# Rescheduling of the layer mixer and of the split norms: fold, convolution and decayed-query placement, tile shares, second-part reciprocal, low and middle matmul order behind a norm

A Trainium2 kernel in raw Bass, reviewed for correctness before it was run.

## The reference

~~~python
import jax, jax.numpy as jnp
from jax import lax
import numpy as np
D_MODEL = 1024
BATCH = 1
SEQ = 512
DEPTH = 2
GRID_W = 64
CTX_LEN = 256
MIX_WIDTH = D_MODEL
RET_WIDTH = MIX_WIDTH // 2
RET_HEADS = 8
RET_HEAD_DIM = RET_WIDTH // RET_HEADS
FOURIER_WIDTH = MIX_WIDTH // 4
FOURIER_GROUPS = 4
CONV_WIDTH = MIX_WIDTH // 4
CONV_GROUPS = 4
CHUNK = 128
ROPE_BASE = 10000.0
FFN_HIDDEN = ((8 * D_MODEL // 3 + 127) // 128) * 128
EPS = 1e-6
Q0 = 0
K0 = Q0 + RET_WIDTH
V0 = K0 + RET_WIDTH
G0 = V0 + RET_WIDTH
F0 = G0 + RET_WIDTH
CB0 = F0 + FOURIER_WIDTH
CC0 = CB0 + CONV_WIDTH
CH0 = CC0 + CONV_WIDTH
IN_WIDTH = CH0 + CONV_WIDTH
kernel_name = 'hybrid_retention_fourier_shortconv_dit'
def rmsnorm(x, g=None):
    xf = x.astype(jnp.float32)
    y = xf * lax.rsqrt(jnp.mean(xf * xf, axis=-1, keepdims=True) + EPS)
    if g is not None:
        y = y * g.astype(jnp.float32)
    return y.astype(x.dtype)
def dwconv3(x, w):
    xp = jnp.pad(x, ((0, 0), (1, 1), (0, 0)))
    return xp[:, :-2] * w[0] + xp[:, 1:-1] * w[1] + xp[:, 2:] * w[2]
def axial_rope(T):
    rows = T // GRID_W
    row = jnp.repeat(jnp.arange(rows, dtype=jnp.float32), GRID_W)
    col = jnp.tile(jnp.arange(GRID_W, dtype=jnp.float32), rows)
    n_freq = RET_HEAD_DIM // 4
    freq = ROPE_BASE ** (-jnp.arange(n_freq, dtype=jnp.float32) / n_freq)
    ang = jnp.concatenate([row[:, None] * freq, col[:, None] * freq], axis=-1)
    return jnp.cos(ang)[None, :, None, :], jnp.sin(ang)[None, :, None, :]
def apply_rope(t, cos, sin):
    half = t.shape[-1] // 2
    t1, t2 = t[..., :half], t[..., half:]
    return jnp.concatenate([t1 * cos - t2 * sin, t1 * sin + t2 * cos], axis=-1)
def _to_chunks(t):
    B, T, H, d = t.shape
    return t.reshape(B, T // CHUNK, CHUNK, H, d)
def _state_decay(log_decay):
    i = jnp.arange(CHUNK, dtype=jnp.float32)
    zeta = jnp.exp(log_decay[:, None] * (CHUNK - 1.0 - i))
    return zeta, jnp.exp(log_decay * CHUNK)
def _chunk_states(kc, vc, log_decay, init):
    zeta, chunk_decay = _state_decay(log_decay)
    u = jnp.einsum('bnjhd,hj,bnjhe->nbhde', kc, zeta, vc)
    def step(state, u_n):
        return chunk_decay[None, :, None, None] * state + u_n, state
    final, prev = lax.scan(step, init, u)
    return prev, final
def retention_scan(q, k, v, log_decay, init):
    B, T, H, d = q.shape
    i = jnp.arange(CHUNK, dtype=jnp.float32)
    diff = i[:, None] - i[None, :]
    intra = jnp.where(diff >= 0, jnp.exp(log_decay[:, None, None] * jnp.maximum(diff, 0.0)), 0.0)
    xi = jnp.exp(log_decay[:, None] * (i + 1.0))
    qc, kc, vc = _to_chunks(q), _to_chunks(k), _to_chunks(v)
    scores = jnp.einsum('bnihd,bnjhd->bnhij', qc, kc) * intra
    o_intra = jnp.einsum('bnhij,bnjhe->bnihe', scores, vc)
    prev, final = _chunk_states(kc, vc, log_decay, init)
    o_cross = jnp.einsum('bnihd,hi,nbhde->bnihe', qc, xi, prev)
    return (o_intra + o_cross).reshape(B, T, H, d), final
def fourier_mix(f):
    B, T, Cf = f.shape
    fg = f.astype(jnp.float32).reshape(B, T, FOURIER_GROUPS, Cf // FOURIER_GROUPS)
    out = jnp.fft.fft2(fg, axes=(1, 3), norm='ortho').real
    return out.reshape(B, T, Cf).astype(f.dtype)
def _heads(a, B, T):
    return a.astype(jnp.float32).reshape(B, T, RET_HEADS, RET_HEAD_DIM)
def token_mixers(p, log_decay_f, log_decay_b, init_f, init_b, conv_w, rope):
    B, T, _ = p.shape
    q = _heads(p[..., Q0:K0], B, T)
    k = _heads(p[..., K0:V0], B, T) * RET_HEAD_DIM ** -0.5
    v = _heads(p[..., V0:G0], B, T)
    if rope is not None:
        cos, sin = rope
        q = apply_rope(q, cos, sin)
        k = apply_rope(k, cos, sin)
    o_f, s_f = retention_scan(q, k, v, log_decay_f, init_f)
    o_b, s_b = retention_scan(q[:, ::-1], k[:, ::-1], v[:, ::-1], log_decay_b, init_b)
    o = o_f + o_b[:, ::-1]
    o = o * lax.rsqrt(jnp.mean(o * o, axis=-1, keepdims=True) + EPS)
    ret = o.reshape(B, T, RET_WIDTH).astype(p.dtype) * jax.nn.silu(p[..., G0:F0])
    four = fourier_mix(p[..., F0:CB0])
    conv = p[..., CB0:CC0] * dwconv3(p[..., CC0:CH0] * p[..., CH0:IN_WIDTH], conv_w)
    return jnp.concatenate([ret, four, conv], axis=-1), s_f, s_b
def conv_ffn(h, w_up, w_conv, w_down):
    u = dwconv3(h @ w_up, w_conv)
    val, gate = jnp.split(u, 2, axis=-1)
    return (val * jax.nn.silu(gate)) @ w_down
def setup_inputs(seed: int = 0) -> dict:
    key = jax.random.key(seed)
    ks = jax.random.split(key, 14)
    f32 = jnp.float32
    def nrm(k, shape, scale):
        return jax.random.normal(k, shape, f32) * scale
    base = np.log(2.0 ** (5.0 + np.arange(RET_HEADS)) - 1.0).astype(np.float32)
    return {
        'x': nrm(ks[0], (BATCH, SEQ, D_MODEL), 1.0),
        'c': nrm(ks[1], (BATCH, D_MODEL), 1.0),
        'ctx': nrm(ks[2], (BATCH, CTX_LEN, D_MODEL), 1.0),
        'c_ctx': nrm(ks[3], (D_MODEL,), 1.0),
        'w_mod': nrm(ks[4], (DEPTH, D_MODEL, 6 * D_MODEL), D_MODEL ** -0.5),
        'b_mod': nrm(ks[5], (DEPTH, 6 * D_MODEL), 0.02),
        'w_in': nrm(ks[6], (DEPTH, D_MODEL, IN_WIDTH), D_MODEL ** -0.5),
        'ret_decay_logit': jnp.asarray(base) + nrm(ks[7], (DEPTH, 2, RET_HEADS), 0.1),
        'mix_conv_w': nrm(ks[8], (DEPTH, 3, CONV_WIDTH), 3 ** -0.5),
        'w_out': nrm(ks[9], (DEPTH, MIX_WIDTH, D_MODEL), MIX_WIDTH ** -0.5),
        'ffn_w_up': nrm(ks[10], (DEPTH, D_MODEL, 2 * FFN_HIDDEN), D_MODEL ** -0.5),
        'ffn_conv_w': nrm(ks[11], (DEPTH, 3, 2 * FFN_HIDDEN), 3 ** -0.5),
        'ffn_w_down': nrm(ks[12], (DEPTH, FFN_HIDDEN, D_MODEL), FFN_HIDDEN ** -0.5),
        'final_norm_g': 1.0 + nrm(ks[13], (D_MODEL,), 0.05),
    }
def reference(x, c, ctx, c_ctx, w_mod, b_mod, w_in, ret_decay_logit, mix_conv_w, w_out,
              ffn_w_up, ffn_conv_w, ffn_w_down, final_norm_g):
    B, T, _ = x.shape
    Bc, Lc, _ = ctx.shape
    rope = axial_rope(T)
    zero_state = jnp.zeros((Bc, RET_HEADS, RET_HEAD_DIM, RET_HEAD_DIM), jnp.float32)
    silu_c = jax.nn.silu(c)
    silu_cc = jax.nn.silu(c_ctx)
    for l in range(DEPTH):
        last = l == DEPTH - 1
        sh1, sc1, g1, sh2, sc2, g2 = jnp.split((silu_c @ w_mod[l] + b_mod[l])[:, None, :], 6, axis=-1)
        csh1, csc1, cg1, csh2, csc2, cg2 = jnp.split(silu_cc @ w_mod[l] + b_mod[l], 6)
        log_decay = jax.nn.log_sigmoid(ret_decay_logit[l].astype(jnp.float32))
        hc = rmsnorm(ctx) * (1 + csc1) + csh1
        if last:
            kv = hc @ w_in[l][:, K0:G0]
            kc = _heads(kv[..., :RET_WIDTH], Bc, Lc) * RET_HEAD_DIM ** -0.5
            vc = _heads(kv[..., RET_WIDTH:], Bc, Lc)
            st_f = _chunk_states(_to_chunks(kc), _to_chunks(vc), log_decay[0], zero_state)[1]
            st_b = _chunk_states(_to_chunks(kc[:, ::-1]), _to_chunks(vc[:, ::-1]), log_decay[1], zero_state)[1]
        else:
            y_c, st_f, st_b = token_mixers(hc @ w_in[l], log_decay[0], log_decay[1],
                                           zero_state, zero_state, mix_conv_w[l], None)
        hx = rmsnorm(x) * (1 + sc1) + sh1
        y_x, _, _ = token_mixers(hx @ w_in[l], log_decay[0], log_decay[1],
                                 st_f, st_b, mix_conv_w[l], rope)
        x = x + g1 * (y_x @ w_out[l])
        x = x + g2 * conv_ffn(rmsnorm(x) * (1 + sc2) + sh2, ffn_w_up[l], ffn_conv_w[l], ffn_w_down[l])
        if not last:
            ctx = ctx + cg1 * (y_c @ w_out[l])
            ctx = ctx + cg2 * conv_ffn(rmsnorm(ctx) * (1 + csc2) + csh2, ffn_w_up[l], ffn_conv_w[l], ffn_w_down[l])
    return rmsnorm(x, final_norm_g)
_drawn_inputs = setup_inputs
def setup_inputs(seed=0):
    import zlib
    import numpy as np
    out = dict(_drawn_inputs(seed))
    spreads = {}
    factors = {}
    for name, (base, spread) in spreads.items():
        noise = np.random.default_rng([zlib.crc32(name.encode()), seed]).standard_normal(out[name].shape)
        drawn = base * np.exp(spread * noise) if base else spread * noise
        out[name] = __import__('jax').numpy.asarray(drawn.astype(out[name].dtype))
    for name, factor in factors.items():
        out[name] = (out[name] * factor).astype(out[name].dtype)
    return out
~~~

## The kernel before

This version passed the check below.

Parts that the change does not touch are left out, as marked.

~~~python
import concourse.bass as bass
from concourse import mybir
from concourse.alu_op_type import AluOpType as ALU
import numpy as np
P = 128
T, C = 512, 256
TC = T + C
D = 1024
KB = D // P
DEPTH = 2
H, HD = 8, 64
HB = H * HD // P
CH = 128
NLC, NCC = T // CH, C // CH
FB = 256 // P
FG = 64
HID = 2816
NHB = HID // P
GROUPS = [8, 7, 7]
HALF = TC // 2
BANK = 512
EPS = 1e-6
GRID_W = 64
ROPE_BASE = 10000.0
SH1, SC1, G1, SH2, SC2, G2 = range(6)
START_SLOTS = 6
CG = 32
def start_place(b):
    return b if b < START_SLOTS else b - START_SLOTS + 2
Y_ORDER = [6, 7, 0, 1, 2, 3, 4, 5]
NLF = NLC // 2
# ... lines 32 to 47 left out
PLAN = stream_plan()
K_SLABS, V_SLABS, Q_SLABS = [0, 1, 2, 4], [3, 5, 7, 9], [6, 8, 10, 11]
# ... lines 50 to 63 left out
def split_ready(s, half):
    if type(s) is int and s == 0:
        return 2 + 4 * half
    if type(s) is int and s == 1:
        return 4 + 4 * half
    return 4 * s + 2 + 2 * half
def pair_uses(s):
    return (s - sum(dft_slabs(l) for l in range(DEPTH) if PLAN[l, "dft"] < s)) // 2
MOD_ORDER = ([(0, k, b) for k in (SC1, SH1, G1, SH2, SC2, G2) for b in range(KB)]
             + [(1, k, b) for k in (SC1, SH1, G1, SH2, SC2, G2) for b in range(KB)])
MOD_START = 2 * KB
NORMS = ["n2_0", "n1_1", "n2_1", "final"]
def group_tokens(a, b):
    return (b - a) // (P // CG)
def norm_parts(name):
    return [(0, 0, T), (1, T, TC)] if name in NORMS[:2] else [(0, 0, C), (0, C, T)]
POOL_LOWS = ([5, 6, 7], [1, 3, 5])
POOL_LOWS_ALL = sum(len(ks) for ks in POOL_LOWS)
HIGH_LAG, LOW_LAG = 1, 6
SUMS_BEHIND, ROOTS_BEHIND = (0, 2), (0, 5)
SECOND_LAG = 3
NT = 5
SUMS_AT, ROOTS_AT = 5, 3
def pool_lows_before(name, part, k):
    return POOL_LOWS_ALL * NORMS.index(name) + part * len(POOL_LOWS[0]) + len([j for j in POOL_LOWS[part] if j < k])
def low_ready(norms, pool_low, name, part, k):
    if k in POOL_LOWS[part]:
        return pool_low, pool_lows_before(name, part, k) + 1
    first = part * (KB - len(POOL_LOWS[0]))
    return norms[name]["h_ready"], first + len([j for j in range(k + 1) if j not in POOL_LOWS[part]])
MODS_UNIT = [2, 2, 2, 2, 4, 4, 0, 0]
MODS_SLAB = {2: 2, 6: 2, 7: 2, 9: 2, 10: 2, 11: 2, 12: 2, 13: 2}
MODS_KVQ = sum(MODS_UNIT)
MODS_FIRST_OUT = [2, 2, 2, 2]
MODS_LAST = 2
MODS_AT = {PLAN[0, "up", g] + 2 * i + 1: 1 for g in (0, 1) for i in range(GROUPS[g])}
MODS_AT.update({PLAN[0, "up", 2] + 2 * i + 1: 1 for i in range(0, GROUPS[2], 2)})
MODS_AT.update({PLAN[0, "down", g] + j: n for g, pair in ((0, (2, 1)), (1, (2, 1)), (2, (2, 1)))
                for j in range(KB - 2 * (g == 2)) for n in (pair[j % 2],)})
EARLY_LOWS = KB - FB
HIGH_BEHIND = {0: [(0, 0)], 2: [(0, 1)], 3: [(1, 0), (1, 1)]}
def out_front(s):
    for l in range(DEPTH):
# ... lines 107 to 112 left out
VALUES_EARLY = 2
KEYS_EARLY = 4
MIXER_LEAD = KB
MIXER_TAIL = 4
STATE_SHARE = 2
MOD_KIND = [SC1, SH1, G1, SH2, SC2, G2]
# ... lines 119 to 122 left out
def retention_plan(l):
    c0, c1 = NLC, NLC + 1
    items = [("state", (c0, None, 4), (c1, None, 4)), ("state", (c1, 4, 0), (c0, 4, 3))]
    if l == 0:
        items += [("chunk", c0, T, slice(HD, P), 4), ("chunk", c1, T + CH, slice(0, HD), 4)]
    pairs = [("state", (c, c, c + 1), (NLC - 1 - c, NLC - 1 - c, NLC - 2 - c)) for c in range(NLC - 1)]
    chunk = [("chunk", c, c * CH, slice(0, P), c) for c in range(NLC)]
    return items + [pairs[0], pairs[1], chunk[1], pairs[2], chunk[2], chunk[0], chunk[3]]
def states_ready(n):
    return 2 * n - 1 if n else 0
def state_bank(n):
    return 2 if n == 2 else 3
def state_first(plan, i):
    return next((item[0] for item in plan[i + 1:] if item[0] in ("state", "roots")), None) == "state"
def query_directions(rows):
    return [d for d in range(2) if rows.start <= HD * d < rows.stop]
def mixer_plan(l):
    order = retention_plan(l)
    chunks = [item for item in order if item[0] == "chunk"]
    states = [item for item in order if item[0] == "state"]
    steps = [states[:2]]
    states = states[2:]
    if l:
        steps.append([states.pop(0)])
    for n, item in enumerate(chunks):
        if n == 0:
            steps.append([("scores",) + item[1:]] + ([states.pop(0)] if l else []))
        steps.append([("out",) + item[1:]] + ([states.pop(0)] if states else []))
        steps.append(([("scores",) + chunks[n + 1][1:]] if n + 1 < len(chunks) else []) + [("sums",) + item[1:]])
        steps.append([("roots",) + item[1:]])
    tiles = [("tile", phase, j, k) for phase, n in (("cch", 2 * FB), ("cbf", 2 * FB), ("g", HB))
             for j in range(n) for k in range(KB)]
    plan, used = tiles[:MIXER_LEAD], MIXER_LEAD
    spread, shares = len(tiles) - MIXER_LEAD - MIXER_TAIL, [STATE_SHARE if s[0][0] == "state" else 1 for s in steps]
    for n, step in enumerate(steps):
        upto = MIXER_LEAD + spread * sum(shares[:n + 1]) // sum(shares)
        plan += tiles[used:upto] + step
        used = upto
    half = MIXER_TAIL // 2
    return plan + tiles[used:used + half] + [("channels", 0), ("channels", 1)] + tiles[used + half:]
def build_program(nc, io):
    fp32, f32r = mybir.dt.float32, mybir.dt.float32r
    ACT = mybir.ActivationFunctionType
    top = [(nc.sbuf_base + 63) // 64 * 64]
    def at(name, shape, offset, dt=fp32):
        return nc.alloc_sbuf_tensor_at(name, shape, dt, offset=offset)
    def new(name, shape, dt=fp32):
        t = at(name, shape, top[0], dt)
        top[0] += (int(np.prod(shape[1:])) * 4 + 31) // 32 * 32
        return t
    x = new("x", [P, KB, TC])
    h_hi = new("h_hi", [P, KB, TC], f32r)
    h_lo = new("h_lo", [P, KB, TC], f32r)
    raw = [new(f"raw{i}", [P, 8 * P]) for i in range(2)]
    w_hi = [new(f"w_hi{i}", [P, 8 * P], f32r) for i in range(2)]
    w_lo = [new(f"w_lo{i}", [P, 8 * P], f32r) for i in range(2)]
# ... lines 179 to 188 left out
    root_probe = new("root_probe", [P, 1])
    n_mod = len(MOD_ORDER)
    modv = new("modv", [P, 2, n_mod])
    vec_w = {"bmod": n_mod, "ffnw": DEPTH * 2 * NHB * 3, "mixw": DEPTH * FB * 3, "fng": KB, "logit": DEPTH * 24}
# ... lines 193 to 207 left out
    Y = at("Y", [P, KB, TC], work)
# ... lines 209 to 240 left out
    pair_all = nc.alloc_psum_tensor("pair", [P, 2048], fp32)
    pair = [pair_all[:, 0:1024], pair_all[:, 1024:2048]]
    aux_all = nc.alloc_psum_tensor("aux", [P, 2048], fp32)
# ... lines 244 to 259 left out
    V_ORDER = [0, 1, 4, 5, 2, 3]
# ... lines 261 to 301 left out
    S = []
# ... lines 303 to 326 left out
    with block:
# ... lines 328 to 474 left out
        def _(act):
# ... lines 476 to 508 left out
            def norm(name, ncol, l, sh, x_ready):
# ... lines 510 to 524 left out
                for k in range(KB):
                    for st, a, b in cols:
                        act.wait_ge(s["nt_ready"], len(cols) * k + st + 1)
                        nc.scalar.activation(h_hi[:, k, a:b], nt[k % 2][:, a:b], ACT.Identity,
                                             bias=mod(l, st, sh, k)).then_inc(s["hi_ready"], 1)
# ... lines 530 to 536 left out
            def norm_in_parts(name, first, sh, x_ready):
# ... lines 538 to 544 left out
                def root(part):
                    w = group_tokens(*parts[part][1:])
                    act.wait_ge(s["sums_done"], at_ + part + 1)
                    nc.scalar.activation(roots[:, part, 0:w], part_sum(part, slice(0, P), w), ACT.Sqrt,
                                         bias=eps[:, 0:1], scale=1.0 / D).then_inc(s["rs_ready"], 1)
# ... lines 550 to 566 left out
                for k in (KB - 2, KB - 1):
                    act.wait_ge(part_added, at_ + k - (KB - 3))
                    square(k, 0, mid)
                root(0)
# ... lines 571 to 586 left out
            def x_after(first_slab, ctx):
                def ready(k):
                    act.wait_ge(*drained_by(first_slab + k))
                    if ctx is not None:
                        act.wait_ge(ctx[0], ctx[1] + k + 1)
                return ready
            for l in range(DEPTH):
# ... lines 594 to 657 left out
                for step in mixer_plan(l):
                    if step[0] == "tile":
# ... lines 660 to 667 left out
                        elif phase == "g" and j < 2:
                            act.wait_ge(s["conv_done"], FB)
                            gate(j)
                    elif step[0] == "out":
                        col = step[2]
                        act.wait_ge(s["o_done"], n + 1)
                        nc.scalar.activation(Y[:, 0:HB, col:col + CH], by_block(aux(2)), ACT.Copy)\
                            .then_inc(s["o_copied"], 1)
# ... lines 676 to 687 left out
                def output_hi(k):
                    if k < HB:
                        act.wait_ge(s["y_ready"], k + 1)
                    elif k == 4:
                        act.wait_ge(s["four_ready"], FB * (2 if l == 0 else 1))
                    elif k == 6:
                        act.wait_ge(s["conv_done"], FB)
                        act.wait_ge(done, PLAN[l, "g"] + HB)
                    nc.scalar.activation(h_hi[:, k, 0:nlat], Y[:, k, 0:nlat], ACT.Copy).then_inc(s["y_hi"], 1)
# ... lines 697 to 754 left out
        def _(dve):
            steps = [0]
            def chain(ins, base=None):
                steps[0] += 1
                ins.then_inc(dve_chain, 1)
                dve.wait_ge(dve_chain, steps[0] if base is None else base + steps[0])
            def mod_dots(j, slab, scratch=aux01):
                col = MOD_START + j
# ... lines 763 to 771 left out
            def ring_mods(m, n, scratch=aux01):
                for j in range(m, m + n):
                    dve.wait_ge(mod_loaded[j % 2], 16 * (j // 2 + 1))
                    mod_dots(j, mod_slot[j % 2][:, :], scratch)
            def one_plus(l, kind, ready):
                c, n = mod_col(l, kind), mod_streams(mod_col(l, kind))
                nc.vector.tensor_scalar(modv[:, 0:n, c:c + KB], modv[:, 0:n, c:c + KB], 1.0, None, ALU.add).then_inc(ready, 1)
            dve.wait_ge(fills, 2)
            def log_decays():
# ... lines 781 to 814 left out
            def norm(name, ncol, l, sc, sh):
# ... lines 816 to 825 left out
                for _, a, b in cols:
                    w = group_tokens(a, b)
                    nc.vector.reciprocal(both_roots[:, at_:at_ + w], both_roots[:, at_:at_ + w]).then_inc(s["rinv_ready"], 1)
                    at_ += w
                if name == "n1_0":
# ... lines 831 to 848 left out
                def low(k):
                    for st, a, b in cols:
                        dve.wait_ge(s["hi_ready"], len(cols) * k + st + 1)
                        nc.vector.scalar_tensor_tensor(h_lo[:, k, a:b], nt[k % 2][:, a:b], mod(l, st, sh, k),
                                                       h_hi[:, k, a:b].bitcast(fp32), ALU.add, ALU.subtract)\
                            .then_inc(s["h_ready"], 1)
                for k in range(KB):
                    if k > 1:
                        dve.wait_ge(s["h_ready"], len(cols) * (k - 1))
                    scale(k)
                    low(k)
            def norm_in_parts(name, first, kind, sc, sh, mods=None, mods_in=None):
# ... lines 861 to 869 left out
                def add_part(k, part, n):
# ... lines 871 to 873 left out
                    nc.vector.tensor_tensor(sq_sum[:, a:b], sq_sum[:, a:b], sq[k % 2][:, a:b], ALU.add)\
                        .then_inc(s["sq_added"], 1)
                def invert(part):
                    w = group_tokens(*parts[part][1:])
                    dve.wait_ge(s["rs_ready"], at_ + part + 1)
                    nc.vector.reciprocal(roots[:, part, 0:w], roots[:, part, 0:w]).then_inc(s["rinv_ready"], 1)
                def scale(part, k):
                    st, a, b = parts[part]
                    if k == 0:
                        dve.wait_ge(s["rbc_ready"], at_ + part + 1)
                    n = KB * part + k
                    if n >= NT:
# ... lines 886 to 895 left out
                def finish(part, k):
                    _, a, b = parts[part]
                    if k == 0:
                        dve.wait_ge(s["rbc_ready"], at_ + part + 1)
                    nc.vector.scalar_tensor_tensor(by_group(fin[:, k, a:b]), spread_banks(name, part)[:, :, 0:group_tokens(a, b)], vec("fng", k),
                                                   by_group(x[:, k, a:b]), ALU.mult, ALU.mult).then_inc(out_ready, 1)
                for k in (KB - 2, KB - 1):
# ... lines 903 to 905 left out
                    if k == KB - 2:
                        add_square(name, ncol, (k - 1) % 2, k - 1)
                    dve.wait_ge(part_done, at_ + k - (KB - 3))
                    update(k, 0, part_added)
                add_part(KB - 2, 0, KB - 1)
                if mods_in is not None:
                    mods_in()
                invert(0)
                dve.wait_ge(done, first + KB - 1)
                update(KB - 2, 1, drained[0])
                if sc is None:
                    finish(0, 0)
                    add_part(KB - 2, 1, KB + 1)
                else:
                    scale(0, 0)
                    scale(0, 1)
                    add_part(KB - 2, 1, KB + 1)
                    scale(0, 2)
                dve.wait_ge(done, first + KB)
                update(KB - 1, 1, drained[1])
                if sc is None:
                    for k in range(1, 4):
                        finish(0, k)
                    invert(1)
                    for k in range(4, KB):
                        finish(0, k)
                    for k in range(KB):
                        finish(1, k)
                    return
                lows = [[k for k in range(KB) if k not in POOL_LOWS[part]] for part in range(2)]
                for k in (3, None, 4, 5, None, 6, None, 7):
                    if k is None:
                        low(0, lows[0].pop(0))
                    else:
                        scale(0, k)
                invert(1)
                for k in lows[0]:
                    low(0, k)
                for k in range(2):
                    scale(1, k)
                for k in range(KB):
                    if k + 2 < KB:
                        scale(1, k + 2)
                    if k in lows[1]:
                        low(1, k)
            m = 0
            for l in range(DEPTH):
                s = S[l]
                cols = layer_cols(l)
                nlat = cols[-1][2]
                if l == 0:
                    norm("n1_0", TC, 0, SC1, SH1)
                def rope(buf, unit):
                    p = unit % 2
                    dve.wait_ge(rot_loaded[p], 64 * (l * HB + unit // 2 + 1))
                    chain(nc.vector.tensor_tensor(rot[p][:, :], rot[p][:, :], rope_sin[:, :], ALU.mult))
                    chain(nc.vector.tensor_tensor(buf, buf, rope_cos[:, :], ALU.mult))
# ... lines 963 to 981 left out
                for j in range(HB - 2):
                    rope(Y[:, j, 0:T], HB + j)
                    if l == 0:
                        ring_mods(m, MODS_UNIT[HB + j], spare)
                        m += MODS_UNIT[HB + j]
                def convolution(b):
                    w = [vec("mixw", (l * FB + b) * 3 + t) for t in range(3)]
                    dve.wait_ge(*drained_by(PLAN[l, "cch"] + 2 * b + 1))
                    if b:
                        dve.wait_ge(s["conv_done"], b)
                    chain(nc.vector.tensor_scalar(ct[:, 0:nlat], z[:, b, 0:nlat], w[1], None, ALU.mult))
                    for _, a0, a1 in cols:
# ... lines 994 to 998 left out
                    nc.vector.tensor_tensor(Y[:, 6 + b, 0:nlat], Y[:, 6 + b, 0:nlat], ct[:, 0:nlat], ALU.mult)\
                        .then_inc(s["conv_done"], 1)
                def fold(b):
                    f, odd, h = Y[:, 4 + b, 0:T], ct[:, b * T // 2:(b + 1) * T // 2], T // 2
                    dve.wait_ge(*drained_by(PLAN[l, "cbf"] + 2 * b + 1))
# ... lines 1004 to 1006 left out
                if l == 0:
                    dve.wait_ge(mod_used, m)
                pairs = [item for item in retention_plan(l) if item[0] == "state"]
                def scaled_values(n):
                    for d in range(2):
# ... lines 1012 to 1015 left out
                def decayed(n):
                    for d, (_, prev, to) in enumerate(pairs[n][1:]):
                        r = slice(HD * d, HD * d + HD)
                        chain(nc.vector.tensor_tensor(state[r, to, :, :], state[r, prev, :, :],
                                                      cdec[r, :].unsqueeze(2).to_broadcast([HD, H, HD]), ALU.mult))
                chunks = [item for item in retention_plan(l) if item[0] == "chunk"]
                def decayed_queries(n):
                    _, _, col, rows, _ = chunks[n]
                    for d in query_directions(rows):
                        for hh in range(2):
                            to, r = slice(HD * d, HD * d + HD), slice(HD * hh, HD * hh + HD)
                            nc.vector.tensor_tensor(qxi[to, hh, :, :], Y[r, 0:HB, col:col + CH], xi[r, d, :, :], ALU.mult)\
                                .then_inc(s["qxi_ready"], 1)
                dve.wait_ge(s["v_moved"], NLC + NCC - 1)
                for n in range(VALUES_EARLY):
                    scaled_values(n)
                for j in (HB - 2, HB - 1):
                    rope(Y[:, j, 0:T], HB + j)
                dve.wait_ge(s["roped"], 2 * HB)
                scaled_values(VALUES_EARLY)
                def prepare(n):
                    if n > VALUES_EARLY:
                        scaled_values(n)
                    decayed(n)
                n_state = n_chunk = n_scores = 0
                conv_due, put_off = [], []
                plan = mixer_plan(l)
                for at_, item in enumerate(plan):
                    if item[0] == "tile":
                        _, phase, j, k = item
                        if k == KB - 1 and phase == "cch" and j % 2:
                            slab, b = PLAN[l, "cch"] + j, j // 2
                            dve.wait_ge(*drained_by(slab - 1))
                            dve.wait_ge(done, slab + 1)
                            nc.vector.tensor_tensor(halves(z[:, b, 0:nlat], nlat), in_halves(1, nlat), halves(z[:, b, 0:nlat], nlat),
                                                    ALU.mult)\
                                .then_inc(drained[1], 1)
                        if k == KB - 1 and phase == "cbf" and j % 2 == 0:
                            conv_due.append(j // 2)
                        if k == KB - 1 and phase == "g" and j == 0:
                            while conv_due:
                                convolution(conv_due.pop(0))
                            dve.wait_ge(s["conv_done"], FB)
                            for b in range(FB):
                                fold(b)
                        continue
                    if item[0] == "state":
                        n_state += 1
                        dve.wait_ge(s["u_done"], n_state)
                        U = aux(state_bank(n_state)).rearrange("p (h e) -> p h e", h=H)
                        if n_state == 1:
                            nc.vector.tensor_copy(state[:, NLC, :, :], U).then_inc(s["state_ready"], 1)
                        else:
                            for d, (_, prev, to) in enumerate(item[1:]):
                                r = slice(HD * d, HD * d + HD)
                                nc.vector.tensor_tensor(state[r, to, :, :], U[r], state[r, to, :, :], ALU.add)\
                                    .then_inc(s["state_ready"], 1)
                        dve.wait_ge(s["state_ready"], states_ready(n_state))
                        if state_first(plan, at_):
                            prepare(n_state)
                        elif n_state < len(pairs):
                            put_off.append(n_state)
                        if n_state == 1:
                            decayed_queries(0)
                        continue
                    if item[0] == "channels":
                        continue
                    name, c, col, rows, slot = item
                    q = Y[:, 0:HB, col:col + CH]
                    if name == "out":
                        if conv_due:
                            convolution(conv_due.pop(0))
                        if n_chunk + 1 < len(chunks):
                            dve.wait_ge(s["o_done"], n_chunk + 1)
                            decayed_queries(n_chunk + 1)
                    if name == "scores":
                        n_scores += 1
                        dve.wait_ge(s["scores_done"], n_scores)
                        for p in range(2):
                            nc.vector.tensor_tensor(St[:, p, :, :], by_block(aux(p)), mask[:, p, :, :], ALU.mult)\
                                .then_inc(s["St_ready"], 1)
                    elif name == "sums":
                        dve.wait_ge(s["hrs_ready"], n_chunk + 1)
                        nc.vector.reciprocal(roots[:, 1, :], roots[:, 0, :]).then_inc(s["hrinv_ready"], 1)
                    elif name == "roots":
                        dve.wait_ge(s["hbc_done"], n_chunk + 1)
                        dve.wait_ge(s["o_copied"], n_chunk + 1)
                        nc.vector.tensor_tensor(q, one_of_each, q, ALU.mult).then_inc(s["o_ready"], 1)
                        n_chunk += 1
                        if put_off:
                            prepare(put_off.pop(0))
                dve.wait_ge(s["o_ready"], n_chunk)
                def gated(j):
                    dve.wait_ge(*drained_by(PLAN[l, "g"] + j))
                    nc.vector.tensor_tensor(Y[:, j, 0:nlat], Y[:, j, 0:nlat], sg[j % 2][:, 0:nlat], ALU.mult)\
                        .then_inc(s["y_ready"], 1)
                def output_lo(n):
                    k = Y_ORDER[n]
                    dve.wait_ge(s["y_hi"], n + 1)
                    nc.vector.tensor_tensor(h_lo[:, k, 0:nlat], Y[:, k, 0:nlat], h_hi[:, k, 0:nlat].bitcast(fp32),
                                            ALU.subtract).then_inc(s["y_split"], 1)
                gated(0)
                gated(1)
                for n in range(dft_slabs(l)):
                    dve.wait_ge(s["G_hi_ready"], n + 1)
                    nc.vector.tensor_tensor(G_lo[:, n, :], aux(n % 2), G_hi[:, n, :].bitcast(fp32),
                                            ALU.subtract).then_inc(s["G_split"], 1)
                    if n < 2:
                        gated(2 + n)
                    else:
                        output_lo(n - 2)
                def middle_out():
                    dve.wait_ge(done, PLAN[l, "dft"] + NLF)
# ... lines 1129 to 1135 left out
                dve.wait_ge(s["mid_ready"], 1)
                for b in range(FB):
                    nc.vector.scalar_tensor_tensor(
                        Y[:, 4 + b, 0:T].rearrange("p (t s) -> p t s", s=2),
# ... lines 1140 to 1247 left out
        def _(pe):
# ... lines 1249 to 1259 left out
            def begin(p, s, uses):
                pe.wait_ge(split, split_ready(s, 0))
                if uses is not None:
                    pe.wait_ge(drained[p], uses)
            def tile(p, s, n, order, hi, lo, cols, ready, kinds=(0, 1, 2)):
                k = order[n]
                if n == 4 and 0 in kinds:
# ... lines 1267 to 1285 left out
            def last_late(n, others):
                return ([(0, k) for k in range(n - 1)] + [(1, k) for k in range(others)] + [(0, n - 1)]
                        + [(1, k) for k in range(others, n)])
            def high_weights_first(s, order, hi, lo, cols, ready):
                pe.wait_ge(front_high, front_highs(s, 0))
                pe.wait_ge(drained[0], pair_uses(s))
                for kind, blocks in ((0, range(4)), (2, range(2)), (1, range(4)), (2, range(2, 4))):
                    if kind == 1:
                        pe.wait_ge(split, 4 * s + 2)
                    for n in blocks:
                        if kind != 1:
                            pe.wait_ge(*ready(n)[kind // 2])
                        wt, xt = ((w_hi, hi), (w_lo, hi), (w_hi, lo))[kind]
                        for a, b in cols:
# ... lines 1300 to 1302 left out
                ins.then_inc(half_done[0], 1)
            def first_pair(first, order, hi, lo, cols, ready, turns, high_first=False):
                uses = pair_uses(first) or None
                if high_first:
# ... lines 1307 to 1344 left out
            def sum_squares(name, k):
# ... lines 1346 to 1354 left out
                ins.then_inc(s["sq_summed"] if k < KB - 1 else s["sums_done"], 1)
            def part_tile(p, s, n, order, hi, lo, name, part, ready, halves_=(0, 1, 2)):
                k = order[n]
                _, a, b = norm_parts(name)[part]
# ... lines 1359 to 1399 left out
            def part_roots(name, part):
                s = norms[name]
                _, a, b = norm_parts(name)[part]
                pe.wait_ge(s["rinv_ready"], 2 * NORMS.index(name) + part + 1)
                w = group_tokens(a, b)
                spread_by_rows(spread_banks(name, part), roots[:, part, 0:w], w).then_inc(s["rbc_ready"], 1)
            def slabs_into_norm(first, order, hi, lo, cols, ready, name, free, turns=None):
                rest = (order, hi, lo, cols, ready)
                first_pair(first, *rest, turns or last_late(len(order), 5 if name in NORMS[:2] else 4), turns is not None)
                slabs(first + 2, KB // 2 - 2, *rest)
                s0, at_ = first + KB - 2, 2 * NORMS.index(name)
                one = (order, hi, lo, name)
                for p in range(2):
                    begin(p, s0 + p, pair_uses(s0))
                    for n in range(len(order)):
                        ins = part_tile(p, s0 + p, n, *one, 0, None)
                    ins.then_inc(part_done, 1)
                for p in range(2):
                    pe.wait_ge(part_added, at_ + p + 1)
                    for n in range(len(order)):
                        if p == 0 and n == SUMS_AT:
                            for w in free:
                                pe.wait_ge(*w)
                            part_sums(name, 0)
                        if p and n == ROOTS_AT:
                            part_roots(name, 0)
                        part_tile(p, s0 + p, n, *one, 1, None)
                if name == "final":
                    part_sums(name, 1)
                    part_roots(name, 1)
            def pair_behind_norm(first, name):
                s, uses = norms[name], pair_uses(first)
                one = (all_k, h_hi, h_lo, name)
                def ready(part, n):
                    return (s["hi_ready"], KB * part + n + 1), low_ready(norms, pool_low, name, part, n)
                turns = in_turns(KB, HIGH_LAG)
                for n in range(len(turns) + LOW_LAG):
                    if n < len(turns):
                        p, k = turns[n]
                        if k == 0:
                            begin(p, first + p, uses)
                        part_tile(p, first + p, k, *one, 0, ready, (0, 1))
                        if turns[n] == SUMS_BEHIND:
                            part_sums(name, 1)
                        if turns[n] == ROOTS_BEHIND:
                            part_roots(name, 1)
                    if n >= LOW_LAG:
                        p, k = turns[n - LOW_LAG]
                        part_tile(p, first + p, k, *one, 0, ready, (2,))
                for p in range(2):
                    lag = 0 if p else SECOND_LAG
                    for n in range(KB + lag):
                        if n < KB:
                            part_tile(p, first + p, n, *one, 1, ready, (0, 1))
                        if n >= lag:
                            part_tile(p, first + p, n - lag, *one, 1, ready, (2,))
            def spread_roots(name, part):
                s, at_ = norms[name], group_tokens(0, T) * part
                w = group_tokens(*layer_cols(0)[part][1:])
                pe.wait_ge(s["rinv_ready"], part + 1)
                spread(aux(2 + part), both_roots[:, at_:at_ + w], w).then_inc(s["rbc_ready"], 1)
            pe.wait_ge(fills, 2)
            all_k = list(range(KB))
            for l in range(DEPTH):
                s = S[l]
                both, lat = [(0, HALF), (HALF, TC)], [(0, T)]
                cols = both if l == 0 else lat
                n1, n2 = norms[f"n1_{l}"], norms[f"n2_{l}"]
                if l == 0:
                    pe.wait_ge(x_loaded[0], 16)
                    keep_busy(3)
                    for k in range(KB):
                        sum_squares("n1_0", k)
# ... lines 1473 to 1558 left out
                def misc_free():
                    if n_state:
                        pe.wait_ge(s["state_ready"], states_ready(n_state))
                    if n_chunk:
                        pe.wait_ge(s["o_ready"], n_chunk)
                for item in mixer_plan(l):
                    if item[0] == "tile":
# ... lines 1566 to 1586 left out
                    if item[0] == "channels":
                        if item[1] == 0:
                            pe.wait_ge(consts_loaded, 16 * 4)
                            pe.wait_ge(s["St_ready"], 2 * n_chunk)
                            pe.wait_ge(s["o_ready"], n_chunk)
                        channels(item[1])
                        continue
                    name, c, col, rows, slot = item
                    if name == "scores":
# ... lines 1596 to 1599 left out
                        if n_chunk:
                            pe.wait_ge(s["o_ready"], n_chunk)
                        n_scores += 1
                        for b in range(HB):
# ... lines 1604 to 1608 left out
                    elif name == "out":
                        n_queries += 2 * len(query_directions(rows))
                        pe.wait_ge(s["qxi_ready"], n_queries)
                        pe.wait_ge(s["state_ready"], states_ready(n_state))
                        pe.wait_ge(s["St_ready"], 2 * (n_chunk + 1))
                        if n_chunk:
                            pe.wait_ge(s["osq_ready"], n_chunk)
                            pe.wait_ge(s["o_ready"], n_chunk)
                        for b in range(HB):
                            for hh in range(2):
# ... lines 1619 to 1621 left out
                        for b in range(HB):
                            for hh in range(2):
                                r = slice(HD * hh, HD * hh + HD)
                                ins = nc.tensor.matmul(aux(2)[r, b * CH:b * CH + CH],
                                                       vtok[:, c, (2 * b + hh) * HD:(2 * b + hh + 1) * HD],
                                                       St[:, hh, b, :], start=False, stop=True, skip_group_check=True)
                        ins.then_inc(s["o_done"], 1)
                    elif name == "sums":
                        misc_free()
                        pe.wait_ge(s["osq_ready"], n_chunk + 1)
                        for b in range(HB):
                            ins = nc.tensor.matmul(aux(3)[b * CG:b * CG + CG, 0:CH], head_sum, osq[:, b, :],
                                                   start=True, stop=True)
                        ins.then_inc(s["hsum_done"], 1)
                    else:
                        pe.wait_ge(s["hrinv_ready"], n_chunk + 1)
                        pe.wait_ge(s["St_ready"], 2 * n_scores)
                        for b in range(HB):
# ... lines 1640 to 1642 left out
                        n_chunk += 1
                pe.wait_ge(s["osq_ready"], n_chunk)
                pe.wait_ge(s["o_ready"], n_chunk)
                nd = dft_slabs(l)
                for n in range(nd):
# ... lines 1648 to 1696 left out
def tables():
# ... lines 1698 to 1703 left out
    row, colm = np.repeat(np.arange(rows), GRID_W), np.tile(np.arange(GRID_W), rows)
    ang = np.concatenate([row[:, None] * freq, colm[:, None] * freq], axis=-1).T
    parts.append(np.tile(np.cos(ang), (4, 1)))
    parts.append(np.tile(np.concatenate([-np.sin(ang), np.sin(ang)]), (2, 1)))
    scale = HD ** -0.5
    parts += [np.maximum(diff, 0), (diff >= 0) * scale, np.maximum(-diff, 0), (diff <= 0) * scale]
    parts += [np.tile(i + 1, (P, 1)), np.tile(CH - i, (P, 1))]
# ... lines 1711 to 1736 left out
def kernel(x, c, ctx, c_ctx, w_mod, b_mod, w_in, ret_decay_logit, mix_conv_w, w_out, ffn_w_up, ffn_conv_w,
# ... lines 1738 to 1789 left out
    io = {k[3:]: nc.dram_tensor(k, v.shape, mybir.dt.from_np(v.dtype), kind="ExternalInput").ap()
          for k, v in arrays.items()}
    io["out"] = nc.dram_tensor("out", (KB, P, T), mybir.dt.float32, kind="ExternalOutput").ap()
# ... lines 1793 to 1797 left out
~~~

## The change

The change shortens stalls without changing the arithmetic. In the mixer, VectorE takes a state update ahead of the next chunk's decayed queries, and runs the folds after a chunk's roots; layer 1 puts more weight tiles before its first output step. In the split norms, the reciprocal of the second part's roots is issued earlier so that TensorE can spread them sooner. Behind the norm, some low-part matmuls of `n2_0` are held back, and the middle products of `n2_1` trail the high ones by one turn.

~~~diff
--- before.py
+++ after.py
@@ -81,8 +81,10 @@
 POOL_LOWS_ALL = sum(len(ks) for ks in POOL_LOWS)
 HIGH_LAG, LOW_LAG = 1, 6
 SUMS_BEHIND, ROOTS_BEHIND = (0, 2), (0, 5)
 SECOND_LAG = 3
+HELD_LOWS = {"n2_0": 4}
+MIDDLE_LAG = {"n2_1": 1}
 NT = 5
 SUMS_AT, ROOTS_AT = 5, 3
 def pool_lows_before(name, part, k):
     return POOL_LOWS_ALL * NORMS.index(name) + part * len(POOL_LOWS[0]) + len([j for j in POOL_LOWS[part] if j < k])
@@ -153,8 +155,10 @@
     tiles = [("tile", phase, j, k) for phase, n in (("cch", 2 * FB), ("cbf", 2 * FB), ("g", HB))
              for j in range(n) for k in range(KB)]
     plan, used = tiles[:MIXER_LEAD], MIXER_LEAD
     spread, shares = len(tiles) - MIXER_LEAD - MIXER_TAIL, [STATE_SHARE if s[0][0] == "state" else 1 for s in steps]
+    if l:
+        shares[[s[0][0] for s in steps].index("out")] = STATE_SHARE
     for n, step in enumerate(steps):
         upto = MIXER_LEAD + spread * sum(shares[:n + 1]) // sum(shares)
         plan += tiles[used:upto] + step
         used = upto
@@ -932,14 +936,15 @@
                     for k in range(KB):
                         finish(1, k)
                     return
                 lows = [[k for k in range(KB) if k not in POOL_LOWS[part]] for part in range(2)]
-                for k in (3, None, 4, 5, None, 6, None, 7):
+                for k in (3, None, 4, 5, None, 6, "invert", None, 7):
                     if k is None:
                         low(0, lows[0].pop(0))
+                    elif k == "invert":
+                        invert(1)
                     else:
                         scale(0, k)
-                invert(1)
                 for k in lows[0]:
                     low(0, k)
                 for k in range(2):
                     scale(1, k)
@@ -1037,9 +1042,9 @@
                     if n > VALUES_EARLY:
                         scaled_values(n)
                     decayed(n)
                 n_state = n_chunk = n_scores = 0
-                conv_due, put_off = [], []
+                conv_due, put_off, fold_due = [], [], []
                 plan = mixer_plan(l)
                 for at_, item in enumerate(plan):
                     if item[0] == "tile":
                         _, phase, j, k = item
@@ -1052,13 +1057,9 @@
                                 .then_inc(drained[1], 1)
                         if k == KB - 1 and phase == "cbf" and j % 2 == 0:
                             conv_due.append(j // 2)
                         if k == KB - 1 and phase == "g" and j == 0:
-                            while conv_due:
-                                convolution(conv_due.pop(0))
-                            dve.wait_ge(s["conv_done"], FB)
-                            for b in range(FB):
-                                fold(b)
+                            fold_due = list(range(FB))
                         continue
                     if item[0] == "state":
                         n_state += 1
                         dve.wait_ge(s["u_done"], n_state)
@@ -1076,14 +1077,19 @@
                         elif n_state < len(pairs):
                             put_off.append(n_state)
                         if n_state == 1:
                             decayed_queries(0)
+                        elif plan[at_ - 1][0] == "out":
+                            dve.wait_ge(s["o_done"], n_chunk + 1)
+                            decayed_queries(n_chunk + 1)
                         continue
                     if item[0] == "channels":
                         continue
                     name, c, col, rows, slot = item
                     q = Y[:, 0:HB, col:col + CH]
                     if name == "out":
+                        if plan[at_ + 1][0] == "state":
+                            continue
                         if conv_due:
                             convolution(conv_due.pop(0))
                         if n_chunk + 1 < len(chunks):
                             dve.wait_ge(s["o_done"], n_chunk + 1)
@@ -1103,8 +1109,14 @@
                         nc.vector.tensor_tensor(q, one_of_each, q, ALU.mult).then_inc(s["o_ready"], 1)
                         n_chunk += 1
                         if put_off:
                             prepare(put_off.pop(0))
+                        if fold_due:
+                            while conv_due:
+                                convolution(conv_due.pop(0))
+                            dve.wait_ge(s["conv_done"], FB)
+                            while fold_due:
+                                fold(fold_due.pop(0))
                 dve.wait_ge(s["o_ready"], n_chunk)
                 def gated(j):
                     dve.wait_ge(*drained_by(PLAN[l, "g"] + j))
                     nc.vector.tensor_tensor(Y[:, j, 0:nlat], Y[:, j, 0:nlat], sg[j % 2][:, 0:nlat], ALU.mult)\
@@ -1432,23 +1444,31 @@
                 one = (all_k, h_hi, h_lo, name)
                 def ready(part, n):
                     return (s["hi_ready"], KB * part + n + 1), low_ready(norms, pool_low, name, part, n)
                 turns = in_turns(KB, HIGH_LAG)
+                middle_lag, held = MIDDLE_LAG.get(name, 0), [(1, k) for k in range(KB - HELD_LOWS.get(name, 0), KB)]
                 for n in range(len(turns) + LOW_LAG):
                     if n < len(turns):
                         p, k = turns[n]
                         if k == 0:
                             begin(p, first + p, uses)
-                        part_tile(p, first + p, k, *one, 0, ready, (0, 1))
+                        part_tile(p, first + p, k, *one, 0, ready, (0,) if middle_lag else (0, 1))
+                    if middle_lag and middle_lag <= n < len(turns) + middle_lag:
+                        p, k = turns[n - middle_lag]
+                        part_tile(p, first + p, k, *one, 0, ready, (1,))
+                    if n < len(turns):
                         if turns[n] == SUMS_BEHIND:
                             part_sums(name, 1)
                         if turns[n] == ROOTS_BEHIND:
                             part_roots(name, 1)
-                    if n >= LOW_LAG:
+                    if n >= LOW_LAG and turns[n - LOW_LAG] not in held:
                         p, k = turns[n - LOW_LAG]
                         part_tile(p, first + p, k, *one, 0, ready, (2,))
                 for p in range(2):
                     lag = 0 if p else SECOND_LAG
+                    if p:
+                        for q, k in held:
+                            part_tile(q, first + q, k, *one, 0, ready, (2,))
                     for n in range(KB + lag):
                         if n < KB:
                             part_tile(p, first + p, n, *one, 1, ready, (0, 1))
                         if n >= lag:
~~~

## The check

The check is the build for the chip, then a run in the instruction-level simulator with its race detector on. The run must end, and the outputs must be finite and agree with the reference within bounds. The ways it can end:

A. it passes
B. a data race: two accesses to the same memory (SBUF, PSUM or DRAM) that nothing orders, a PSUM bank conflict among them
C. a semaphore race: a wait that different increments can meet, or an increment or clear that is not ordered with a wait and can change what the wait sees
D. deadlock or hang: instructions wait on each other for ever, whether the build finds the cycle, the simulator stops, or the run times out
E. NaN or inf turns up in an output or on the way
F. wrong values: finite, but they differ from the reference by more than the check allows
G. a read of memory that was never written or still holds another tile's data, or an access out of bounds
H. the build refuses the kernel: no space, an operand or instruction that the hardware rules do not allow, or a check of the builder such as low-precision accumulation
I. the chip stops the program with an error

## The review, before the run

**Second-part reciprocal, `norm_in_parts` (least trusted).** The old loop ran every `scale(0, k)` and only then `invert(1)`. The new tuple `(3, None, 4, 5, None, 6, "invert", None, 7)` leaves `low(0, 2)` and `scale(0, 7)` behind the reciprocal.

TensorE's `part_roots(name, 1)` waits only for `rinv_ready`, then writes `spread_banks(name, 1)`. It sits at `ROOTS_BEHIND = (0, 5)`, where `hi_ready` proves only that `scale(0, 5)` is done. Until now `rinv_ready` also proved that VectorE had finished reading part 0's spread roots. Now it proves this through k = 6 only.

`scale(0, 7)` presumably reads `spread_banks(name, 0)` from PSUM, as `finish` visibly does. Nothing orders that read against the TensorE write.

Whether this is a fault depends on the banks, and that helper is hidden. TensorE's slabs use `pair`, which leaves the four `aux` banks. The mixer's waits on `o_ready` before scores, out and sums suggest that spreading by rows fills all four `aux` banks, one per row group. If the norms do the same, both parts share banks.

The `final` branch already reads part 0 after `invert(1)`, but by then `update(KB - 1, 1, drained[1])` has emptied `pair`. Part 1 could go there, which would explain why `spread_banks` takes `name`. The middle norms have no such room, since the next slabs hold `pair`. The Trainium skill's PSUM page says that two engines on one bank and quadrant collide even at different columns.

A second risk is a hang. If ScalarE's hidden `root(1)` came after its high of k = 7, it would need `scale(0, 7)`, which is now behind `invert(1)`. The sums are issued at (0, 2), so an earlier place is likelier.

**Mixer plan, layer 1.** The shares now sum to 18, giving cut points 17, 26, 31, 40, 45, 50, 54, 59, 64, 68, 73, 78, 82, 87, 92. The visible engines call the same `mixer_plan(l)`. Tile 31, the second `z` product, moves behind `scores` and the fourth state. TensorE reaches its `done` without needing later VectorE work. Safe.

**Decayed queries.** An out followed by a state is skipped, and the state branch then waits for `o_done` at `n_chunk + 1` before rewriting `qxi`. This happens for outs 0 to 2 in layer 0 and out 0 in layer 1, so `n_chunk + 1` stays in range. Each chunk's queries are made exactly once, and TensorE's out precedes its state. Safe.

**Convolutions.**
- Layer 0 has cuts every 4 tiles. Tiles 39 and 55 queue them; out 3 runs the first and out 4 the second.
- ScalarE waits for `conv_done` 2 at tile 71. VectorE reaches out 4 without ScalarE work past that tile, and runs `convolution` before its `o_done` wait. No cycle.
- Layer 1 runs them at outs 1 and 2, before tile 71.

**Folds.** They run after `roots` 4 of 6 in layer 0 and `roots` 2 of 4 in layer 1, counting from 0. Both precede `channels`, and the wait on `conv_done` protects `ct`. `gate` was already unordered against `fold`, so the two use separate memory. Safe.

**Held lows, `n2_0`.** `held` is (1, 4) to (1, 7). All four run before p = 1 opens part 1, so each product is issued once and part 0 is complete first. The weights are still needed by p = 1's part 1, and `h_lo` is not rewritten. For other names `range(8, 8)` is empty.

**Middle lag, `n2_1`.** Kind 0 comes at turn n, kind 1 at n + 1, kind 2 at n + 6. The loop runs 6 turns past the end, so all 16 middles are issued. The first write is still kind 0. Safe if `part_tile` treats kinds separately, as its existing (0, 1) and (2,) calls suggest.

**Numerics and memory.** Only the order of fp32 accumulation changes. No new buffers, shapes or operands appear.

Chances: A 0.33, B 0.50, C 0.02, D 0.09, E 0.01, F 0.02, G 0.02, H 0.01, I 0.00.

Forecast: B.

## The result

The version failed with a data race.

~~~text
PsumBankConflict: PSUM bank conflict (core 0): DVE READ(aux) and the earlier PE WRITE(aux) both use PSUM bank 4, partitions 0-31, and nothing orders them: the earlier instruction is PE instruction #2048 and engine DVE is only synchronized with PE instructions through #2032. Two engines may not access one 2048-byte PSUM bank within the same 32-partition quadrant at the same time, reads included and whether or not their bytes overlap (here partitions 0-127 on PE and 0-127 on DVE): the bank is one single-ported RAM per partition and the hardware does not arbitrate. On trn2 the NEFF runs to completion and NRT reports TRAINIUM_NC_ERROR_TYPE_PSUM_COLLISION (NRT_EXEC_COMPLETED_WITH_ERR, code 1004), a colliding read can return corrupted data and a colliding Activation or DVE write is mostly dropped; measured for every pairing of a PE write, an Activation read or write and a DVE read or write in one block, clean across quadrants and across banks. Order the two with a semaphore wait, or put them on different banks. (neuron-cc's scheduler fences such pairs, in a pass concourse does not run; Tile serializes the accesses to each PSUM bank.)
Prior Instruction I-8307 :  PE Matmult wait:S[rinv_ready_parts]>=2 out=[dt.float32@aux_set:[[2048, 128], [1, 64]]] in=[dt.float32@roots_74_set+128:[[256, 32], [1, 64]], dt.float32@ident_small_63_set+134:[[300, 32], [0, 128]]] start_tensor_calc=True stop_tensor_calc=True tile_size=(32, 128) tile_position=(0, 0) 
Current Instruction I-4164 : DVE TensorScalarPtr wait:S[h_ready_n2_0]>=3 out=[dt.float32@tv_104_set:[[768, 128], [1, 512]]] in=[dt.float32@aux_set:[[2048, 128], [512, 4], [1, 128]], dt.float32@modv_67_set+39:[[192, 128], [1, 1]], dt.float32@x_49_set+5376:[[6144, 128], [1, 512]]] op0=AluOpType.mult reverse0=False op1=AluOpType.mult reverse1=False apply_transpose=False is_tensor_scalar_addr=False is_scalar_tensor_tensor=True is_tensor_tensor_scan=False negate_second_output=False  update:S[nt_ready_n2_0]++1
~~~

## The repair

A later version passed the same check. Against the failing version:

~~~diff
--- before.py
+++ after.py
@@ -914,42 +914,42 @@
                 add_part(KB - 2, 0, KB - 1)
                 if mods_in is not None:
                     mods_in()
                 invert(0)
                 dve.wait_ge(done, first + KB - 1)
                 update(KB - 2, 1, drained[0])
                 if sc is None:
                     finish(0, 0)
                     add_part(KB - 2, 1, KB + 1)
+                    finish(0, 1)
                 else:
                     scale(0, 0)
                     scale(0, 1)
                     add_part(KB - 2, 1, KB + 1)
                     scale(0, 2)
                 dve.wait_ge(done, first + KB)
                 update(KB - 1, 1, drained[1])
                 if sc is None:
-                    for k in range(1, 4):
+                    for k in range(2, 4):
                         finish(0, k)
                     invert(1)
                     for k in range(4, KB):
                         finish(0, k)
                     for k in range(KB):
                         finish(1, k)
                     return
                 lows = [[k for k in range(KB) if k not in POOL_LOWS[part]] for part in range(2)]
-                for k in (3, None, 4, 5, None, 6, "invert", None, 7):
+                for k in (3, None, 4, 5, None, 6, None, 7):
                     if k is None:
                         low(0, lows[0].pop(0))
-                    elif k == "invert":
-                        invert(1)
                     else:
                         scale(0, k)
+                invert(1)
                 for k in lows[0]:
                     low(0, k)
                 for k in range(2):
                     scale(1, k)
                 for k in range(KB):
                     if k + 2 < KB:
                         scale(1, k + 2)
                     if k in lows[1]:
                         low(1, k)
@@ -1070,19 +1070,19 @@
                             for d, (_, prev, to) in enumerate(item[1:]):
                                 r = slice(HD * d, HD * d + HD)
                                 nc.vector.tensor_tensor(state[r, to, :, :], U[r], state[r, to, :, :], ALU.add)\
                                     .then_inc(s["state_ready"], 1)
                         dve.wait_ge(s["state_ready"], states_ready(n_state))
                         if state_first(plan, at_):
                             prepare(n_state)
                         elif n_state < len(pairs):
                             put_off.append(n_state)
-                        if n_state == 1:
+                        if n_state == 2:
                             decayed_queries(0)
                         elif plan[at_ - 1][0] == "out":
                             dve.wait_ge(s["o_done"], n_chunk + 1)
                             decayed_queries(n_chunk + 1)
                         continue
                     if item[0] == "channels":
                         continue
                     name, c, col, rows, slot = item
                     q = Y[:, 0:HB, col:col + CH]
~~~

## Which parts matter

Each of these was run through the same check:

- only the part of the repair at lines 923 to 923 (from `else:`) of the failing version: failed with a data race, as before
- only the part of the repair at lines 931 to 931 (from `for k in range(1, 4):`) of the failing version: failed with a data race, as before
- only the part of the repair at lines 940 to 947 (from `for k in (3, None, 4, 5, None, 6, "invert", None, 7):`) of the failing version: passed the check
- only the part of the repair at lines 1079 to 1079 (from `if n_state == 1:`) of the failing version: failed with a data race, as before

## Why

**The fault.** The change moves the second part's reciprocal inside the loop of `norm_in_parts`:

`for k in (3, None, 4, 5, None, 6, "invert", None, 7):`

`POOL_LOWS[0]` is `[5, 6, 7]`, so `lows[0]` starts as 0, 1, 2, 3, 4. VectorE's order becomes `scale(0, 6)`, `invert(1)`, `low(0, 2)`, `scale(0, 7)`. `invert(1)` raises `rinv_ready`, and TensorE reads that as leave to write the second part's spread roots. One reader of the first part's roots, `scale(0, 7)`, now stands behind that signal.

**The two instructions in the message.**
- TensorE: `wait:S[rinv_ready_parts]>=2`. In `part_roots`, the wait is `2 * NORMS.index(name) + part + 1`. The value 2 means `n2_0` (index 0), part 1. The output is 64 columns from offset 0 of `aux`. This fits `group_tokens(T, TC)` = 256 / 4 = 64.
- VectorE: it reads `x` at offset 5376 = 7 · 768, so k = 7, column 0. Its `modv` offset 39 is the `SC2` block at 32, plus 7. This is `scale(0, 7)` of `n2_0`. It reads `aux` from offset 0 as four banks of 128 columns, the roots of all 512 tokens of part 0.

Both touch bank 4, and columns 0 to 63 of that bank are the same bytes. So this is more than two neighbours in one bank: the write replaces roots that `scale(0, 7)` still needs.

**Why nothing orders them.** TensorE calls `part_roots(name, 1)` at `ROOTS_BEHIND = (0, 5)`. The tile before it waits for `hi_ready` of 6, which covers the highs through k = 5. `rinv_ready` of 2 covers VectorE's program through `scale(0, 6)`. Neither covers k = 7. On the other side, the wait listed on `scale(0, 7)` is `h_ready_n2_0` of 3. By `low_ready` that count is VectorE's own lows 0 to 2, so it gives no order against TensorE. The message says the same: VectorE is synchronized with TensorE through #2032 only, and the write is #2048.

In the version before, `invert(1)` came after the loop. Program order on VectorE put `scale(0, 7)` ahead of the signal, so `rinv_ready` also served as the release of the banks.

**The repair.** The loop goes back to `(3, None, 4, 5, None, 6, None, 7)`, with `invert(1)` after it. That part alone passed the check. It is a cure: every part 0 scale is again ahead of the increment that TensorE waits for. It gives up the earlier reciprocal.

The other three parts have nothing to do with the fault. Two of them move `finish(0, 1)` forward in the `final` norm. The third changes `if n_state == 1:` to `n_state == 2`. Each alone still failed with a data race. Since the loop part alone passed, the rest of the change passes the check as it stood: shares, folds, decayed queries, held lows and middle lag.

**Not settled.** `spread_banks` and `spread_by_rows` are left out. The message shows one write, in bank 4; whether the other three row groups write the other three banks is not printed. The loop also serves `n1_1` and `n2_1`. The run stopped at `n2_0`, so whether they would have been reported is not run. Why the `final` norm may call `invert(1)` ahead of `finish(0, 4)` is not visible either.

## On a chip

It can: the Trainium skill's page on PSUM says that two engines on one bank and quadrant at once raise a collision error with status 1004, and that colliding reads mostly return wrong data. Even without an overlap in time, the addresses in the message show that if TensorE's write lands first, `scale(0, 7)` takes part 1's roots for columns 0 to 63 of bank 4; that outcome was not run.

## The review in hindsight

The review named the cause and chose the right letter. The step that decided it was to ask what `rinv_ready` had proved besides the reciprocal: "Until now `rinv_ready` also proved that VectorE had finished reading part 0's spread roots. Now it proves this through k = 6 only." It also checked the other wait, at `ROOTS_BEHIND = (0, 5)`, and found that it reaches k = 5 only.

It rested on two guesses about lines left out: that `scale` reads the spread roots from PSUM, and that both parts share `aux` banks. The message bears out both. It even shows shared bytes in bank 4, where the review argued from shared banks alone.

The other risk, a hang through `root(1)`, did not come about at `n2_0`: the TensorE write that waits for `rinv_ready` had run before `scale(0, 7)`. The places the review called safe hold up in the check, since undoing the loop edit alone passed.

## What to carry to other kernels

When an instruction that raises a semaphore is moved earlier, list everything that stood before it in its engine's program, not only its own inputs and output. A count raised for a result may also be the only release of a buffer that the waiter overwrites, and each reader left behind the signal loses that protection. In PSUM, check this by bank and 32-partition quadrant: the PSUM page says that accesses there by two engines at the same time collide even at different columns.
